# A change to a kernel

A Trainium2 kernel in Tile for eight cores. Each change is traced through the code before it is run; then its result is given, and at the end why.

## The inputs

From the reference program:

~~~python
D_MODEL = 1024
BATCH = 1
SEQ = 512
DEPTH = 2
GRID_W = 64
CTX_LEN = 256
N_EVEN = (DEPTH + 1) // 2
N_ODD = DEPTH // 2
HEAD_DIM = 64
ATT_HEADS = D_MODEL // (2 * HEAD_DIM)
KV_HEADS = ATT_HEADS // 4
Q_DIM = ATT_HEADS * HEAD_DIM
KV_DIM = KV_HEADS * HEAD_DIM
ATT_COLS = Q_DIM + 2 * KV_DIM
WINDOW = 128
BLOCK = 128
SPAN = BLOCK + 2 * WINDOW
AXIS_DIM = HEAD_DIM // 2
ROPE_BASE = 10000.0
RWKV_N = 64
RWKV_HEADS = D_MODEL // (2 * RWKV_N)
RWKV_DIM = RWKV_HEADS * RWKV_N
DECAY_LORA = 64
ICLR_LORA = 64
GATE_LORA = 128
RWKV_COLS = 3 * RWKV_DIM + DECAY_LORA + ICLR_LORA + GATE_LORA
RWKV_SPLITS = [RWKV_DIM, 2 * RWKV_DIM, 3 * RWKV_DIM,
               3 * RWKV_DIM + DECAY_LORA, 3 * RWKV_DIM + DECAY_LORA + ICLR_LORA]
IN_COLS = ATT_COLS + RWKV_COLS
FOURIER_GROUPS = 4
D_FF = 4 * D_MODEL
N_MOD = 6
NORM_EPS = 1e-6
GN_EPS = 64e-5
NEG_INF = -1e30
kernel_name = "hybrid_swa_rwkv7_fnet_dit"
~~~

The reference program's inputs, by name, type and shape, before any split over the cores:

~~~text
x: bfloat16 [1, 512, 1024]
c: bfloat16 [1, 1024]
ctx: bfloat16 [1, 256, 1024]
c_ctx: bfloat16 [1024]
ada_w: bfloat16 [2, 1024, 6144]
ada_b: bfloat16 [2, 6144]
norm1_g: bfloat16 [2, 1024]
norm2_g: bfloat16 [2, 1024]
mix_w_in: bfloat16 [1, 1024, 2560]
mix_w_out: bfloat16 [1, 1024, 1024]
attn_sink: bfloat16 [1, 8]
shift_mu_prev: bfloat16 [1, 1792]
shift_mu_next: bfloat16 [1, 1792]
decay_w0: bfloat16 [1, 2, 512]
decay_w2: bfloat16 [1, 2, 64, 512]
iclr_a0: bfloat16 [1, 2, 512]
iclr_a2: bfloat16 [1, 2, 64, 512]
gate_g2: bfloat16 [1, 128, 512]
key_kk: bfloat16 [1, 512]
key_ka: bfloat16 [1, 512]
bonus_rk: bfloat16 [1, 8, 64]
lnx_g: bfloat16 [1, 512]
lnx_b: bfloat16 [1, 512]
fourier_w_out: bfloat16 [1, 1024, 1024]
mlp_w1: bfloat16 [2, 1024, 4096]
mlp_w2: bfloat16 [2, 4096, 1024]
final_g: bfloat16 [1024]
~~~

## The kernel

This version passes the check below. Parts that the changes do not touch are left out, as marked.

~~~python
import math
from contextlib import ExitStack
import numpy as np
import ml_dtypes
import concourse.bass as bass
import concourse.tile as tile
from concourse import mybir
from concourse.kernels.custom_comms.mesh import (
    tile_mesh_allgather_device,
    tile_mesh_alltoall_device,
)
BF = mybir.dt.bfloat16
F32 = mybir.dt.float32
ALU = mybir.AluOpType
AF = mybir.ActivationFunctionType
AX = mybir.AxisListType
ALL = ("core_a", "core_b", "hbm")
G8 = [list(range(8))]
NEG = -1.0e30
PIECES = ((0, 16), (16, 32), (48, 16))
def input_shard_spec():
    return {
# ... lines 23 to 40 left out
def _consts():
# ... lines 42 to 56 left out
    cols["negi4"] = np.tile(fold(-eye), (1, 4))
# ... lines 58 to 116 left out
def bc(ap, n):
    return ap.unsqueeze(len(ap.shape)).to_broadcast([*ap.shape, n])
def bcm(ap, n):
    a = ap.unsqueeze(1)
    return a.to_broadcast([ap.shape[0], n, *ap.shape[1:]])
# ... lines 122 to 136 left out
def _body(tc, nc, ins, outs, pid, off, cb_d, cf_d, ct_d, cc_d, psp, top):
    v, s, g, pe = nc.vector, nc.scalar, nc.gpsimd, nc.tensor
    def pool(st, name):
        return st.enter_context(tc.sbuf_pool(name=name, bufs=1, reuse_waits="tile"))
# ... lines 141 to 145 left out
    def T(name, shape, dt=F32, tag=None, bufs=None):
        if tag:
            return cur[0].tile(shape, dt, name=name, tag=tag, bufs=bufs)
        return cur[0].tile(shape, dt, name=name)
    def TP(name, shape, dt=F32):
        return poolP.tile(shape, dt, name=name)
    def TM(name, shape, dt=F32, tag=None, bufs=None):
        if tag:
            return poolM.tile(shape, dt, name=name, tag=tag, bufs=bufs)
        return poolM.tile(shape, dt, name=name)
    def poolZ_tile(name, shape, dt=F32):
        return poolZ.tile(shape, dt, name=name)
    def F7(name):
        return poolM.tile([128, 768], F32, name=name, tag="f7", bufs=5)
    def PS(shape, dt=F32):
        return psp.tile(shape, dt, name="ps", tag="ps", bufs=5)
    def PA(shape, dt=F32):
        return psp.tile(shape, dt, name="pa", tag="pa", bufs=3)
    def mm(out, lhsT, rhs, start=True, stop=True):
        return pe.matmul(out, lhsT, rhs, start=start, stop=stop, skip_group_check=True)
    junk = poolP.tile([128, 512], BF, name="junk")
    v.memset(junk[:], 0.0)
    def busy(n, cols=512, after=None):
        ps = PA([128, cols])
        with ExitStack() as st:
            if after is not None:
                st.enter_context(tc.issue_after(after.ins))
            for _ in range(n):
                last = mm(ps[:], junk[:, 0:128], junk[:, 0:cols])
        return last
# ... lines 176 to 179 left out
    W = poolZ_tile("W", [128, 8, 384], BF)
    WA = TM("WA", [128, 8, 128], BF)
    WG = TM("WG", [128, 8, 128], BF)
    hT = TM("hT", [128, 8, 768], BF)
# ... lines 184 to 189 left out
    for P in range(6):
        if P == 2:
            CB = T("CB", list(cb_d.shape), BF)
# ... lines 193 to 196 left out
    def cst(name):
        a, b = off[name]
        return CB[:, a:b]
    ident, ones, blk1 = cst("ident"), cst("ones"), cst("blk1")
# ... lines 201 to 225 left out
    CF = T("CF", list(cf_d.shape), F32)
    sy.dma_start(out=CF[:, 0:8], in_=cf_d[:, 0:8])
    fA, fN, fS, _, _, eps12, epsg = (CF[:, j : j + 1] for j in range(7))
    COS, SIN = CF[:, 8:520], CF[:, 520:1032]
    NV = 17
    wo = T("wo", [128, 8, 1024], BF)
    fw = T("fw", [128, 8, 128], BF)
    CC = T("CC", [128, 2, 2, 256], BF)
    w1, w2 = [None, None], [None, None]
    def load_mlp(l):
        w1[l] = T(f"w1_{l}", [128, 8, 512], BF)
        w2[l] = T(f"w2_{l}", [128, 4, 1024], BF)
        s1 = ins["mlp_w1"][l].rearrange("(k p) f -> p k f", p=128)
        s2_ = ins["mlp_w2"][l].rearrange("(f p) d -> p f d", p=128)
        for h in range(2):
            sy.dma_start(out=w1[l][:, 4 * h : 4 * h + 4], in_=s1[:, 4 * h : 4 * h + 4])
        for h in range(2):
            sy.dma_start(out=w2[l][:, 2 * h : 2 * h + 2], in_=s2_[:, 2 * h : 2 * h + 2])
    warm = TP("warm", [128, 1])
# ... lines 245 to 247 left out
    epsn = epst[:]
# ... lines 249 to 258 left out
    for j in range(16):
        last_m0 = mm(m0[:, j, :], aw[0][:, j * 128 : (j + 1) * 128], sil[:])
    busy(7, after=last_m0)
    m0s = poolZ_tile("m0s", [128, 32])
    v.tensor_copy(m0s[:], m0[:].rearrange("p a b -> p (a b)"))
# ... lines 264 to 272 left out
    def sumsq(P, c0_, c1_, j, act):
        if act:
            s.activation(sq[:, c0_:c1_], xin[:, P, c0_:c1_], AF.Square, scale=1.0 / 32, accum_out=msq[:, j : j + 1])
        else:
            v.tensor_tensor_reduce(sq2[:, c0_:c1_], xin[:, P, c0_:c1_], xin[:, P, c0_:c1_], 1.0 / 1024, 0.0, ALU.mult, ALU.add, msq[:, j : j + 1])
    pts = [(PS if k < 5 else PA)([128, 6, 128], BF) for k in range(8)]
    for pp in range(3):
        P0, P1 = 2 * pp, 2 * pp + 1
        sumsq(P0, 0, 1024, P0, pp == 2)
        if pp < 2:
            sumsq(P1, 0, 1024, P1, True)
        else:
            sumsq(P1, 0, 640, P1, True)
            sumsq(P1, 640, 1024, 6, False)
            v.tensor_tensor(msq[:, 5:6], msq[:, 5:6], msq[:, 6:7], op=ALU.add)
        s.activation(ri[:, P0 : P1 + 1], msq[:, P0 : P1 + 1], AF.Sqrt, bias=epsn)
        v.reciprocal(ri[:, P0 : P1 + 1], ri[:, P0 : P1 + 1])
        for P in (P0, P1):
            v.tensor_scalar(xin[:, P], xin[:, P], ri[:, P : P + 1], None, op0=ALU.mult)
            for k in range(8):
                pe.transpose(pts[k][:, P, :], xin[:, P, k * 128 : (k + 1) * 128], ident)
    s.copy(gv[:, 0:16], pv[:, 0:16])
    s.copy(ab[:], pv[:, 16:112])
    v.tensor_copy(W[:, 0, 320:321], m0g[:, 0, 0:1])
    kvo = (pid // 4) * 64
    sy.dma_start(out=W[:, :, 320:384], in_=wsrc[:, :, bass.ds(1792 + pid * 64, 64)])
    sy.dma_start(out=W[:, :, 256:320], in_=wsrc[:, :, bass.ds(640 + kvo, 64)])
    sy.dma_start(out=WG[:], in_=wsrc[:, :, 2432:2560])
    sy.dma_start(out=WA[:, :, 0:64], in_=wsrc[:, :, bass.ds(pid * 64, 64)])
    sy.dma_start(out=WA[:, :, 64:128], in_=wsrc[:, :, bass.ds(512 + kvo, 64)])
# ... lines 303 to 307 left out
    sy.dma_start(out=sink[:], in_=ins["attn_sink"][0:1, 0:1].to_broadcast([128, 1]))
    g2 = T("g2", [128, 64], BF)
    sy.dma_start(out=g2[:], in_=ins["gate_g2"][0])
    grow2 = TM("grow2", [24, 128], BF)
    sy.dma_start(out=grow2[0:16, :], in_=ins["norm2_g"].rearrange("l (k p) -> (l k) p", p=128))
# ... lines 313 to 327 left out
    for k in range(8):
        xv = pts[k][:].rearrange("p a b -> p (a b)")
        if k % 3:
            v.tensor_scalar(hT[:, k, 256:768], xv[:, 256:768], sc1[:, k, 0:1], mod0[:, k, 0:1], op0=ALU.mult, op1=ALU.add)
            v.tensor_scalar(hT[:, k, 0:256], xv[:, 0:256], sc1[:, k, 1:2], mod0[:, k, 1:2], op0=ALU.mult, op1=ALU.add)
        else:
            s.activation(hT[:, k, 256:768], xv[:, 256:768], AF.Identity, scale=sc1[:, k, 0:1], bias=mod0[:, k, 0:1])
            s.activation(hT[:, k, 0:256], xv[:, 0:256], AF.Identity, scale=sc1[:, k, 1:2], bias=mod0[:, k, 1:2])
    s.activation(warm[:], hT[:, 7, 0:1], AF.Sigmoid)
    if True:
        sgw = TM("sgw", [128, 12, 66])
# ... lines 339 to 342 left out
        GT = TM("GT", [128, 12, 128], BF)
        g.memset(GT[:], 0.0)
        QA = TM("QA", [128, 512], BF)
        KA = TM("KA", [128, 769], BF)
# ... lines 347 to 350 left out
        RT = TM("RT", [128, 2, 4, 128], BF)
        g.memset(RT[:], 0.0)
        SS = TM("SS", [128, 12, 64], BF)
        g.memset(SS[:, 0:2], 0.0)
    psk = TM("psk", [1, 512], BF)
    pv = PA([128, NV])
    for h in range(2):
        mm(pv[64 * h : 64 * h + 64, :], rows[:], CB[0:23, off["sel"][0] + NV * h : off["sel"][0] + NV * h + NV])
    vc = T("vc", [128, NV])
    v.tensor_copy(vc[:], pv[:])
    v.memset(vc[0:64, 2:3], 0.0)
    v.memset(vc[0:64, 5:6], 0.0)
    c0 = T("c0", [128, 5])
    v.tensor_tensor(c0[:, 0:3], vc[:, 0:3], vc[:, 3:6], op=ALU.add)
    v.tensor_tensor(c0[:, 3:5], vc[:, 6:8], vc[:, 8:10], op=ALU.add)
    v.tensor_scalar(c0[:], c0[:], -1.0, 1.0, op0=ALU.mult, op1=ALU.add)
    hv = T("hv", [128, 1])
    v.tensor_scalar(hv[:], vc[:, 11:12], -0.5, 1.0, op0=ALU.mult, op1=ALU.add)
    vch = T("vch", [128, 3])
    v.tensor_scalar(vch[:, 0:1], vc[:, 16:17], 0.5, None, op0=ALU.mult)
    v.tensor_scalar(vch[:, 1:3], vc[:, 10:12], 0.5, None, op0=ALU.mult)
    def zmm(c, lo, hi):
        ps = PS([128, hi - lo])
        for k in range(8):
            mm(ps[:], (WA[:, k] if c == 0 else WG[:, k] if c == 640 else W[:, k, c - 128 : c]), hT[:, k, lo:hi], start=k == 0, stop=k == 7)
        return ps
    CTX = ((0, 256), (256, 768))
    dg = TM("dg", [128, 15, 128], BF)
    g.memset(dg[64:128, 3:6], 0.0)
    g.memset(dg[0:64, 6:9], 0.0)
    for i, col in enumerate((c0[:, 3:4], vc[:, 6:7], vc[:, 8:9])):
        v.tensor_scalar(dg[:, i], ident, col, None, op0=ALU.mult)
    idd = ident[0:64, 0:64].unsqueeze(1).to_broadcast([64, 2, 64]), ident[64:128, 64:128].unsqueeze(1).to_broadcast([64, 2, 64])
    for i, cols_ in ((3, (c0[:, 1:2], vc[:, 1:2], vc[:, 4:5])), (6, (c0[:, 0:1], vc[:, 0:1], vc[:, 3:4]))):
        hp = slice(0, 64) if i == 3 else slice(64, 128)
        for j, col in enumerate(cols_):
            (v if i == 3 else g).tensor_scalar(dg[hp, i + j].rearrange("p (a n) -> p a n", a=2), idd[i // 6], col[hp], None, op0=ALU.mult)
    for i, col in enumerate((c0[:, 2:3], vc[:, 2:3], vc[:, 5:6], c0[:, 4:5], vc[:, 7:8], vc[:, 9:10])):
        g.tensor_scalar(dg[:, 9 + i], ident, col, None, op0=ALU.mult)
    def raw(c, lo, hi, o):
        ps = zmm(c, lo, hi)
        s.copy(o[:, lo:hi], ps[:])
    def shift_pe(zb, lo, hi, i):
        n = hi - lo
        ps = PS([128, n])
        mm(ps[:], dg[:, i], zb[:, lo:hi], stop=False)
        mm(ps[:, 1:n], dg[:, i + 1], zb[:, lo : hi - 1], start=False, stop=False)
        mm(ps[:, 0 : n - 1], dg[:, i + 2], zb[:, lo + 1 : hi], start=False, stop=True)
        return ps
    zlb = poolZ_tile("zlb", [128, 768], BF)
# ... lines 401 to 404 left out
    v.tensor_copy(zlb[:, 0:256], ps[0][:])
    s.copy(zlb[:, 256:768], ps[1][:])
    for lo, hi in CTX:
        ps = shift_pe(zlb, lo, hi, 0)
        s.activation(th[0:64, lo:hi], ps[0:64], AF.Tanh)
        v.tensor_copy(th[64:128, lo:hi], ps[64:128])
    zRb = TM("zRb", [128, 768], BF)
# ... lines 412 to 414 left out
    for lo, hi in CTX:
        ps = PA([128, hi - lo])
        mm(ps[:], lor[0:64, :], th[0:64, lo:hi])
        p64 = ps[:].rearrange("p (c t) -> p c t", t=64)
        s.activation(sgw[0:64, lo // 64 : hi // 64, 1:65], p64[0:64], AF.Sigmoid, bias=vc[0:64, 15:16])
        s.activation(sgw[64:128, lo // 64 : hi // 64, 2:66], p64[64:128], AF.Sigmoid, bias=vc[64:128, 15:16])
        ps = (PS if lo else PA)([128, hi - lo])
        last_lor = mm(ps[:], lor[64:128, :], th[64:128, lo:hi])
        pss_.append((ps, lo, hi))
    s.activation(warm[64:128], sgw[64:128, 11, 65:66], AF.Exp)
    with tc.issue_after(last_lor.ins):
        ps = zmm(128, 256, 768)
    v.tensor_copy(zRb[:, 256:768], ps[:])
    for lo, hi in CTX:
        v.tensor_copy(k2[:, lo:hi], shift_pe(zRb, lo, hi, 3)[:])
    D = TM("D", [128, 12, 66])
    for ca, cb_ in ((0, 4), (4, 12)):
        fl = lambda a: a[:, ca:cb_].rearrange("p c t -> p (c t)")
        v.tensor_tensor_scan(fl(D[:]), fl(rst[:]), fl(sgw[:]), 0.0, op0=ALU.mult, op1=ALU.add)
    kkb = TM("kkb", [64, 1], BF)
    v.tensor_copy(kkb[:], vc[0:64, 10:11])
    ksq = TM("ksq", [64, 768], BF)
    v.scalar_tensor_tensor(ksq[:], k2[0:64], vc[0:64, 10:11], k2[0:64], op0=ALU.mult, op1=ALU.mult)
    bb = F7("bb")
    eK = F7("eK")
    eI = F7("eI")
    eR = poolM.tile([128, 512], F32, name="eR", tag="f7", bufs=5)
    c64 = lambda a: a.rearrange("p (c t) -> p c t", t=64)
    s.activation(c64(eK[0:64, :]), D[0:64, :, 0:64], AF.Exp, scale=fA[0:64])
    s.activation(c64(eK[64:128, :]), D[64:128, :, 2:66], AF.Exp, scale=fA[64:128])
    for ps, lo, hi in pss_:
        s.activation(sa[:, lo:hi], ps[:], AF.Tanh, bias=vch[:, 0:1], scale=0.5)
    s.activation(c64(eI[:]), D[:, :, 1:65], AF.Exp, scale=fN)
    KR = TM("KR", [128, 6, 256], BF)
    p2 = lambda a: a.rearrange("p (c t) -> p c t", t=128)
    Bc = TM("Bc", [128, 768], BF)
    v.scalar_tensor_tensor(KR[:, :, 0:128], p2(k2[:]), vc[:, 10:11], p2(eK[:]), op0=ALU.mult, op1=ALU.mult)
    v.scalar_tensor_tensor(bb[:], sa[:], 1.0, k2[:], op0=ALU.add, op1=ALU.mult)
    v.scalar_tensor_tensor(Bc[:], bb[:], vch[:, 1:2], eI[:], op0=ALU.mult, op1=ALU.mult)
    ps = PA([128, 6])
    for P in range(6):
        mm(ps[:, P : P + 1], ksq[:, P * 128 : P * 128 + 128], kkb[:])
    n2 = TM("n2", [128, 6])
    v.tensor_scalar(n2[:], ps[:], eps12, None, op0=ALU.add)
    v.reciprocal(n2[:], n2[:])
    nn2 = TM("nn2", [128, 6])
    v.tensor_scalar(nn2[:], n2[:], -1.0, None, op0=ALU.mult)
    def uid(P, d):
        return d * 6 + P
    EP = [slice(0, 64), slice(64, 128)]
    gmc = cst("gm").rearrange("p (d a n) -> p d a n", d=2, a=2)
    MN = TM("MN", [128, 2, 6, 64], BF)
    MR = TM("MR", [128, 2, 4, 64], BF)
    for d in range(2):
        g.tensor_tensor(MN[:, d], bcm(gmc[:, d, 0], 6), bc(n2[:], 64), op=ALU.mult)
    Kd = TM("Kd", [128, 768], BF)
    Lt = TM("Lt", [128, 12, 64], BF)
    L2 = TM("L2", [128, 12, 64], BF)
    negi4 = cst("negi4").rearrange("p (a n) -> p a n", a=4)
    def gram(out, lhs, roff, d, p0, mask, PX, u0):
        n = 6 - p0
        ps = PX([128, n, 64])
        for P in range(p0, 6):
            for e in range(2):
                o_ = roff + 64 * e
                mm(ps[EP[e], P - p0], lhs[EP[d], P * 128 + 64 * e : P * 128 + 64 * e + 64], KR[EP[d], P, o_ : o_ + 64])
        v.tensor_tensor(out[:, u0 : u0 + n], ps[:], mask, op=ALU.mult)
    for d in range(2):
        gram(Lt, Bc, 0, d, 0, MN[:, d], PA, 6 * d)
    for d in range(2):
        v.tensor_tensor(L2[:, 6 * d : 6 * d + 6], Lt[:, 6 * d : 6 * d + 6], bcm(negi4[:, 0], 6), op=ALU.add)
    for d in range(2):
        g.tensor_tensor(MR[:, d], bcm(gmc[:, d, 1], 4), bc(nn2[:, 2:6], 64), op=ALU.mult)
    zVb = TM("zVb", [128, 768], BF)
    zGb = TM("zGb", [128, 768], BF)
    zvb = TM("zvb", [128, 768], BF)
    sgt = TM("sgt", [128, 512])
    zA = TM("zA", [128, 768], BF)
    with tc.issue_after(last_lor.ins):
        for lo, hi in CTX:
            raw(384, lo, hi, zVb)
        for lo, hi in CTX:
            raw(0, lo, hi, zA)
    s.activation(c64(eR[:]), D[:, 4:12, 1:65], AF.Exp, scale=fA)
    hi_ = slice(64, 128)
    rk = TM("rk", [128, 512], BF)
    def shift_v():
        for lo, hi in CTX:
            s.copy(zvb[:, lo:hi], shift_pe(zVb, lo, hi, 9)[:])
    def shift_r():
        ps = shift_pe(zRb, 256, 768, 6)
        v.tensor_tensor(KR[:, 2:6, 128:256], p2(ps[:]), p2(eR[:]), op=ALU.mult)
        v.scalar_tensor_tensor(rk[hi_], ps[hi_], vc[hi_, 12:13], k2[hi_, 256:768], op0=ALU.mult, op1=ALU.mult)
    def shift_g():
        s.activation(sgt[:], shift_pe(zGb, 256, 768, 12)[:], AF.Tanh, scale=0.5)
    def after(i, f):
        with tc.issue_after(i.ins):
            f()
    edt = TM("edt", [128, 12])
    s.activation(edt[:], D[:, :, 65], AF.Exp, scale=fS)
    ed = TM("ed", [128, 12])
    g.memset(ed[:, 11:12], 1.0)
    kd = F7("kd")
    g.tensor_scalar(kd[:], sa[:], vch[:, 2:3], hv[:], op0=ALU.mult, op1=ALU.add)
    stZ.close()
    stS = ExitStack()
    cur[0] = pool(stS, "S")
    lev = cst("lev").rearrange("p (l d n) -> p l d n", l=6, d=2)
    Tc, Ttc, Wms = [None] * 3, [None] * 3, [None] * 3
    GD = [(0, 0, 0, 0), (0, 0, 1, 1), (1, 1, 1, 1)]
    def level_w(b):
        for gi in range(3):
            ps = (PS if b else PA)([128, 4, 64])
            for j in range(4):
                u = 4 * gi + j
                for ep in EP:
                    if b == 0:
                        mm(ps[ep, j], Lt[ep, u], ident[ep, ep], start=j == 0, stop=False)
                    else:
                        last = mm(ps[ep, j], L2[ep, u], Tc[gi][ep, j])
            if b == 0:
                for ep in EP:
                    last = mm(ps[ep], ident[ep, ep], negi4[ep], start=False, stop=True)
            Wm = T(f"Wm{gi}{b}", [128, 4, 64], BF, tag=f"Wm{gi}", bufs=2)
            if gi != 1:
                v.tensor_tensor(Wm[:], ps[:], bcm(lev[:, b, gi // 2], 4), op=ALU.mult)
            else:
                v.tensor_tensor(Wm[:].rearrange("p (d a) n -> p d a n", d=2), ps[:].rearrange("p (d a) n -> p d a n", d=2),
                                lev[:, b].unsqueeze(2).to_broadcast([128, 2, 2, 64]), op=ALU.mult)
            Wms[gi] = Wm
        return last
    def level_t(b):
        Tn = [None] * 3
        if 0 < b < 5:
            for gi in range(3):
                ps = PS([128, 4, 64])
                for j in range(4):
                    for ep in EP:
                        mm(ps[ep, j], Ttc[gi][ep, j], Wms[gi][ep, j])
                Tn[gi] = T(f"Tn{gi}{b}", [128, 4, 64], BF, tag=f"Tn{gi}", bufs=2)
                s.copy(Tn[gi][:], ps[:])
        for gi in range(3):
            ps = PS([128, 4, 64])
            for j in range(4):
                for ep in EP:
                    last = mm(ps[ep, j], Wms[gi][ep, j], ident[ep, ep] if b == 0 else Ttc[gi][ep, j])
            Ttn = T(f"Tt{gi}{b}", [128, 4, 64], BF, tag=f"Tt{gi}", bufs=2)
            if (b + gi) % 3 == 1 and b:
                v.tensor_copy(Ttn[:], ps[:])
            else:
                s.copy(Ttn[:], ps[:])
            Tc[gi], Ttc[gi] = (Wms[gi] if b == 0 else Tn[gi]), Ttn
        return last
    lo_ = slice(0, 64)
    mge, mle = cst("mge"), cst("mle")
    qk = T("qk", [128, 512], BF)
# ... lines 571 to 575 left out
    def rotary():
        pr = PA([128, 512])
        mm(pr[:], cst("rot"), zA[:, 256:768])
        t1 = poolM.tile([128, 512], F32, name="t1", tag="f7", bufs=5)
        t2 = poolM.tile([128, 512], F32, name="t2", tag="f7", bufs=5)
        g.tensor_tensor(t1[:], zA[:, 256:768], COS, op=ALU.mult)
        v.tensor_tensor(t2[:], pr[:], SIN, op=ALU.mult)
        v.tensor_tensor(qk[:], t1[:], t2[:], op=ALU.add)
    def keys():
        ps = PA([64, 256])
        mm(ps[:], cst("shift"), zA[:, 0:256])
        s.copy(KA[lo_, 0:256], ps[:])
        ps = PA([64, 512])
        mm(ps[:], cst("shift"), qk[:])
        s.copy(KA[lo_, 256:768], ps[:])
    def row_max(b):
        q = qk[lo_, b * 128 : (b + 1) * 128]
        kb0, kb1 = max(b - 1, 0), min(b + 1, 3)
        ps = PA([128, 384])
        n = (kb1 - kb0 + 1) * 128
        mm(ps[:, 0:n], q, KA[lo_, 256 + kb0 * 128 : 256 + (kb1 + 1) * 128], stop=False)
        if b > 0:
            mm(ps[:, 0:128], ident, mle, start=False, stop=b == 3)
        if b < 3:
            mm(ps[:, n - 128 : n], ident, mge, start=False, stop=True)
        v.tensor_reduce(mx[:, b, 0:1], ps[:, 0:n], axis=AX.X, op=ALU.max)
        ps = PA([128, 256])
        mm(ps[:], q, KA[lo_, 0:256])
        v.tensor_reduce(mx[:, b, 1:2], ps[:], axis=AX.X, op=ALU.max)
    def max_rows():
        mxx = T("mxx", [128, 4])
        v.tensor_tensor(mxx[:], mx[:, :, 0], mx[:, :, 1], op=ALU.max)
        v.tensor_scalar(ngm[:], mxx[:], sk8[:], -1.0, op0=ALU.max, op1=ALU.mult)
        pr = PA([128, 512])
        for b in range(4):
            mm(pr[64:65, b * 128 : (b + 1) * 128], ngm[:, b : b + 1], ident)
        s.copy(QA[64:65, :], pr[64:65, :])
    pl = T("pl", [128, 4, 384], BF)
    pcx = T("pcx", [128, 2, 512], BF)
    def scores_part(i):
        if i < 4:
            kb = i
            b0, b1 = max(kb - 1, 0), min(kb + 1, 3)
            n = (b1 - b0 + 1) * 128
            ps = PA([128, 384])
            mm(ps[:, 0:n], KA[0:97, 256 + kb * 128 : 384 + kb * 128], QA[0:97, b0 * 128 : (b1 + 1) * 128], stop=False)
            if kb > 0:
                mm(ps[:, 0:128], ident, mle, start=False, stop=kb == 3)
            if kb < 3:
                mm(ps[:, n - 128 : n], ident, mge, start=False, stop=True)
            s.activation(pl[:, kb, 0:n], ps[:, 0:n], AF.Exp, scale=0.125)
        elif i < 6:
            j = i - 4
            ps = PA([128, 512])
            mm(ps[:], KA[0:97, j * 128 : (j + 1) * 128], QA[0:97, :])
            s.activation(pcx[:, j], ps[:], AF.Exp, scale=0.125)
        else:
            ps = PA([1, 512])
            mm(ps[:], KA[0:97, 768:769], QA[0:97, :])
            s.activation(psk[0:1, :], ps[:], AF.Exp, scale=0.125)
    def weighted():
        po = PA([128, 4, 65])
        for b in range(4):
            qs = slice(b * 128, (b + 1) * 128)
            for j in range(2):
                mm(po[:, b], pcx[:, j, qs], Vt[:, j, 0, :], start=j == 0, stop=False)
            mm(po[:, b, 64:65], psk[0:1, qs], ones[0:1, 0:1], start=False, stop=False)
            kbs = [kb for kb in (b - 1, b, b + 1) if 0 <= kb < 4]
            for kb in kbs:
                o_ = (b - max(kb - 1, 0)) * 128
                last = mm(po[:, b], pl[:, kb, o_ : o_ + 128], Vt[:, 2 + kb, 0, :], start=False, stop=kb == kbs[-1])
        return po
    Vt = TM("Vt", [128, 6, 2, 65], BF)
# ... lines 649 to 654 left out
    def transposed(src, each):
        for h in range(3):
            ps = PA([128, 2, 128], BF)
            for q in range(2):
                pe.transpose(ps[:, q, :], src(2 * h + q), ident)
            each(h, ps)
    def rh_evac(h, ps):
        dst = RHu[:].rearrange("p (d a) n -> p d a n", d=2)[:, :, 2 * h : 2 * h + 2, 0:64]
        s.copy(dst, ps[:].rearrange("p q (d n) -> p d q n", d=2))
    def bn_evac(h, ps):
        for q in range(2):
            s.activation(Bn[:, 2 * h + q], ps[:, q], AF.Identity, scale=nn2[:, 2 * h + q : 2 * h + q + 1])
    m1s = [TP("m1sa", [128, 32]), TP("m1sb", [128, 48])]
    m1g = [TP("m1ga", [128, 8, 32]), TP("m1gb", [128, 8, 48])]
    def m1_part(i):
        m1 = PA([128, 16])
        for j in range(16):
            last = mm(m1[:, j : j + 1], aw[i + 1][:, j * 128 : (j + 1) * 128], sil[:, 0:1])
        o = m1s[0][:, 16 * i : 16 * i + 16] if i < 2 else m1s[1][:, 16 * i - 32 : 16 * i - 16]
        if i < 4:
            s.copy(o, m1[:])
            return last, None
        return last, (o, m1[:])
    def m1_gather(i):
        tile_mesh_allgather_device(tc, m1g[i][:], m1s[i][:], "R p f -> S p R f", replica_groups=G8, stream=next(streams))
    def readout_grams():
        for d in range(2):
            gram(Gr[:, :, 0], Bc, 128, d, 2, MR[:, d], PA, 4 * d)
        for d in range(2):
            gram(Gr[:, :, 1], Kd, 128, d, 2, bcm(gmc[:, d, 1], 4), PA, 4 * d)
    def readout_ps(e):
        ps = PS([128, 4, 64])
        for P in range(2, 6):
            for d in range(2):
                mm(ps[EP[d], P - 2], WU[EP[e], uid(P, d), 0:64], Gr[EP[e], 4 * d + P - 2, 0])
        return ps
    def readout_rt(ps, e, d):
        v.tensor_tensor(RT[EP[d], d, :, EP[e]], ps[EP[d]], KR[EP[d], 2:6, 128 + 64 * e : 192 + 64 * e], op=ALU.add)
    def readout_py(py, P):
        for d in range(2):
            for e in range(2):
                mm(py[EP[e], P - 2], Gr[EP[e], 4 * d + P - 2, 1], Vt[EP[e], P, 1, 0:64], start=P == 2 and d == 0, stop=False)
                mm(py[EP[e], P - 2], Gr[EP[e], 4 * d + P - 2, 0], WU[EP[e], uid(P, d), 64:128], start=False, stop=False)
    l_ = level_w(0)
    l_ = level_t(0)
    l_ = level_w(1)
    transposed(lambda P: KR[:, P, 0:128], rh_evac)
    l_ = level_t(1)
    g.tensor_tensor(kd[:], kd[:], k2[:], op=ALU.mult)
    last_kd = g.tensor_tensor(Kd[:], kd[:], eI[:], op=ALU.mult)
    with tc.issue_after(last_kd.ins):
        g.tensor_copy(ed[0:64, 0:11], edt[0:64, 0:11])
        for i in range(11):
            c_ = [2, 1, 0, 11, 10, 9, 8, 7, 6, 5, 4][i]
            g.tensor_copy(ed[64:128, i : i + 1], edt[64:128, c_ : c_ + 1])
    after(l_, shift_v)
    rotary()
    g.tensor_copy(QA[lo_], qk[lo_])
    l_ = level_w(2)
    keys()
    after(l_, lambda: raw(640, 256, 512, zGb))
    l_ = level_t(2)
    after(l_, shift_r)
    transposed(lambda P: zvb[:, P * 128 : (P + 1) * 128], lambda h, ps: s.copy(Vt[:, 2 * h : 2 * h + 2, :, 0:64], ps[:].rearrange("p q (a n) -> p q a n", a=2)))
    row_max(0)
    row_max(1)
    l_ = level_w(3)
    for d in range(2):
        gram(Ak, Kd, 0, d, 0, bcm(gmc[:, d, 0], 6), PS, 6 * d)
    after(l_, lambda: raw(640, 512, 768, zGb))
    l_ = level_t(3)
    row_max(2)
    row_max(3)
    m1_part(0)
    after(l_, shift_g)
    sgb = T("sgb", [128, 512], BF)
    g.tensor_scalar(sgb[:], sgt[:], 0.5, 0.5, op0=ALU.mult, op1=ALU.add)
    l_ = level_w(4)
    transposed(lambda P: Bc[:, P * 128 : (P + 1) * 128], bn_evac)
    transposed(lambda P: Kd[:, P * 128 : (P + 1) * 128], lambda h, ps: s.copy(Kt[:, 2 * h : 2 * h + 2], ps[:]))
    unit = [(P, d) for d in range(2) for P in range(6)]
    for gi in range(3):
        ps = PA([128, 4, 64])
        for j in range(4):
            u = 4 * gi + j
            for ep in EP:
                mm(ps[ep, j], Ak[ep, u], Vt[ep, unit[u][0], 1, 0:64])
        s.copy(RHu[:, 4 * gi : 4 * gi + 4, 64:128], ps[:])
    l_ = level_t(4)
    max_rows()
    m1_part(1)
    m1_gather(0)
    level_w(5)
    readout_grams()
    level_t(5)
    WU = T("WU", [128, 12, 128], BF)
    for gi in range(3):
        ps = PS([128, 4, 128])
        for j in range(4):
            for ep in EP:
                mm(ps[ep, j], Ttc[gi][ep, j], RHu[ep, 4 * gi + j])
        (v.tensor_copy if gi == 1 else s.copy)(WU[:, 4 * gi : 4 * gi + 4], ps[:])
    Hs = poolM.tile([128, 12, 64], F32, name="Hs", tag="f7", bufs=5)
    slotR = [1, 0, 5, 4, 3, 2]
    for e in range(2):
        ep = slice(64 * e, 64 * e + 64)
        i64 = ident[ep, ep]
        for d in range(2):
            dp = slice(64 * d, 64 * d + 64)
            par = e if d == 0 else 1 - e
            pg = PS([128, 6, 64])
            ph = PS([128, 6, 64])
            for P in range(6):
                j, u = (P if d == 0 else slotR[P]), uid(P, d)
                mm(pg[dp, j], WU[ep, u, 0:64], Bn[ep, P, dp], stop=False)
                mm(pg[dp, j], i64, i64, start=False, stop=True)
                mm(ph[dp, j], Bn[ep, P, dp], WU[ep, u, 64:128], stop=False)
                mm(ph[dp, j], Kt[ep, P, dp], Vt[ep, P, 1, 0:64], start=False, stop=True)
            s.copy(GT[dp].rearrange("p (a b) n -> p a b n", b=2)[:, :, par, 64 * d : 64 * d + 64], pg[dp])
            edv = ed[dp].rearrange("p (a b) -> p a b", b=2)[:, :, par]
            v.tensor_tensor(Hs[dp].rearrange("p (a b) n -> p a b n", b=2)[:, :, par, :], ph[dp], bc(edv, 64), op=ALU.mult)
    WCS = TP("WCS", [128, 8, 256], BF)
    def fourier_weights(i):
        q, m = i // 2, i % 2
        ps = PA([128, 2, 128])
        for w in range(2):
            for kk_ in range(2):
                last = mm(ps[:, w], CC[:, w, kk_, m * 128 : (m + 1) * 128], fw[:, 2 * q + kk_, :], start=kk_ == 0, stop=kk_ == 1)
        s.copy(WCS[:, i, :], ps[:].rearrange("p a b -> p (a b)"))
        return last
    md = TP("md", [128, 80])
    def md_part(i):
        a_, n_ = (0, 32) if i == 0 else (32, 48)
        v.tensor_reduce(md[:, a_ : a_ + n_], m1g[i][:].rearrange("p r f -> p f r"), axis=AX.X, op=ALU.add)
        v.tensor_tensor(md[:, a_ : a_ + n_], md[:, a_ : a_ + n_], ab[:, 16 + a_ : 16 + a_ + n_], op=ALU.add)
    def sc_part(nm, a, gq):
        t_ = TP(nm, [128, 8])
        v.scalar_tensor_tensor(t_[:], md[:, a : a + 8], 1.0, gv[:, gq : gq + 8], op0=ALU.add, op1=ALU.mult)
        return t_[:]
    gt1 = [md[:, 0:8], md[:, 48:56]]
    sh2 = [md[:, 8:16], md[:, 56:64]]
    gt2 = [md[:, 24:32], md[:, 72:80]]
    sh11 = md[:, 32:40]
    def mult8(nm, a_, b_):
        o = TP(nm, [128, 8])
        v.tensor_tensor(o[:], a_, b_, op=ALU.mult)
        return o[:]
    one = TP("one", [1, 1])
    v.memset(one[:], 1.0)
    gfin = gv[:, 32:40]
    shb = TP("shb", [128, 3, 8], BF)
    pv = PA([128, 24], BF)
    pe.transpose(pv[:], grow2[:], ident[0:24, 0:24])
    s.copy(gv[:, 16:40], pv[:])
    rps = [readout_ps(e) for e in range(2)]
    busy(4)
    v.tensor_copy(SS[:, 1], Hs[:, 0])
    py = PA([128, 4, 64])
    bo = T("bo", [128, 512])
    Gs = T("Gs", [128, 512])
    Bs = T("Bs", [128, 512], BF)
    pb = {}
    def bonus_mm():
        pb[0] = PS([128, 512])
        mm(pb[0][hi_], blk1[hi_, 64:128], rk[hi_])
    def gate_mm():
        pb[1] = PS([128, 512])
        mm(pb[1][hi_], g2[:], sgb[:])
    def bonus(h):
        hc = slice(256 * h, 256 * h + 256)
        v.tensor_tensor(bo[hi_, hc], pb[0][hi_, hc], zvb[hi_, 256 + 256 * h : 512 + 256 * h], op=ALU.mult)
    def bias(h):
        hc = slice(256 * h, 256 * h + 256)
        v.scalar_tensor_tensor(Bs[hi_, hc], bo[hi_, hc], vc[hi_, 14:15], pb[1][hi_, hc], op0=ALU.add, op1=ALU.mult)
    vfill = {1 + 2 * e + d: (lambda e=e, d=d: readout_rt(rps[e], e, d)) for e in range(2) for d in range(2)}
    for h in range(2):
        vfill[5 + h] = lambda h=h: bonus(h)
        vfill[7 + h] = lambda h=h: bias(h)
    early = {}
    def early_scales():
        early["s20"] = sc_part("s20", 16, 16)
        early["gs0"] = mult8("gs0", gt1[0], early["s20"])
        v.tensor_copy(shb[:, 0], sh2[0])
    pfill = {i: [lambda i=i: scores_part(i - 1)] for i in range(1, 8)}
    pfill[3].append(bonus_mm)
    for i in range(4, 8):
        pfill[i].append(lambda i=i: readout_py(py, i - 2))
    pfill[5].append(gate_mm)
    for i in range(8, 11):
        pfill[i] = [lambda: busy(2, 256)]
    vfill[9] = lambda: md_part(0)
    vfill[10] = early_scales
    for i in range(1, 11):
        ps = PS([128, 64])
        step = mm(ps[:], GT[:, i], SS[:, i])
        upd = v.scalar_tensor_tensor(SS[:, i + 1], ps[:], ed[:, i : i + 1], Hs[:, i], op0=ALU.mult, op1=ALU.add)
        with tc.issue_after(step.ins):
            for f in pfill[i]:
                f()
        if i in vfill:
            with tc.issue_after(upd.ins):
                vfill[i]()
    s.activation(warm[0:1], psk[0:1, 0:1], AF.Sqrt, scale=0.0, bias=epsn[0:1])
    s.activation(Gs[hi_], pb[1][hi_], AF.Identity, scale=vc[hi_, 13:14])
    def shift_bias(l):
        ps = PA([128, 4])
        for f in range(4):
            for k in range(8):
                mm(ps[:, f : f + 1], w1[l][:, k, f * 128 : (f + 1) * 128], shb[:, l, k : k + 1], start=k == 0, stop=k == 7)
        o = TP(f"sb{l}", [128, 4])
        v.tensor_copy(o[:], ps[:])
        return o
    for P in range(2, 6):
        for e in range(2):
            j = 2 * (P - 2) + e
            es = slice(64 * e, 64 * e + 64)
            mm(py[es, P - 2], RT[:, 0, P - 2, es], SS[:, 4 + j], start=False, stop=False)
            last_py = mm(py[es, P - 2], RT[:, 1, P - 2, es], SS[:, 11 - j], start=False, stop=True)
    cat = T("cat", [128, 512], BF)
    with tc.issue_after(last_py.ins):
        po = weighted()
    busy(2, after=last_py)
    bst = T("bst", [128, 4, 6])
    mv = T("mv", [128, 4, 2])
    for P in range(4):
        v.bn_stats(bst[:, P], py[:, P])
    for P in range(4):
        v.bn_aggr(mv[:, P], bst[:, P])
    yc = T("yc", [128, 4, 64])
    v.tensor_tensor(yc[:], py[:], bc(mv[:, :, 0], 64), op=ALU.subtract)
    sd = T("sd", [128, 4])
    s.activation(sd[:], mv[:, :, 1], AF.Sqrt, bias=epsg)
    v.reciprocal(sd[:], sd[:])
    yt = T("yt", [128, 4, 64], BF)
    last_yt = v.tensor_tensor(yt[:], yc[:], bc(sd[:], 64), op=ALU.mult)
    pty = PS([128, 512], BF)
    for P in range(4):
        last_gn = pe.transpose(pty[hi_, P * 128 : (P + 1) * 128], yt[:, P], ident)
    with tc.issue_after(last_yt.ins):
        rz = T("rz", [128, 4])
        v.reciprocal(rz[:], po[:, :, 64])
        ao = T("ao", [128, 4, 64], BF)
        v.tensor_tensor(ao[:], po[:, :, 0:64], bc(rz[:], 64), op=ALU.mult)
        pto = PA([64, 512], BF)
        for b in range(4):
            pe.transpose(pto[:, b * 128 : (b + 1) * 128], ao[:, b], ident)
        s.copy(cat[lo_], pto[:])
    yg = T("yg", [128, 512], BF)
    v.tensor_tensor(yg[hi_], pty[hi_], Gs[hi_], op=ALU.mult)
    last_cat = v.tensor_tensor(cat[hi_], yg[hi_], Bs[hi_], op=ALU.add)
    rec = TP("rec", [128, 8, 64], BF)
    tile_mesh_alltoall_device(tc, rec[:], cat[:].rearrange("p (r t) -> p r t", r=8), replica_groups=G8, stream=next(streams))
    xT = TP("xT", [128, 512])
    pt = PA([128, 8, 64], BF)
    for k in range(8):
        pe.transpose(pt[:, k, :], xo[:, k * 128 : (k + 1) * 128], ident[0:64, 0:64])
    s.copy(xT[:], pt[:].rearrange("p k t -> p (k t)"))
    s20 = early["s20"]
    gs = [early["gs0"]]
    with tc.issue_after(last_gn.ins):
        sb0 = shift_bias(0)
    with tc.issue_after(last_gn.ins):
        for i in range(4):
            fourier_weights(i)
    stS.close()
    stM.close()
    cur[0] = pool(top, "Q")
    CT = T("CT", [128, 2, 4, 512], BF)
    sy.dma_start(out=CT[:], in_=ct_d[:, :, :].rearrange("w (k p) n -> p w k n", p=128))
    load_mlp(1)
    def k3(ap):
        return ap.rearrange("p (k t) -> p k t", k=8)
    roots = []
    def rsqrt(x_, nm, n, pre=None):
        q_ = T(nm + "q", [128, 8, n], BF)
# ... lines 930 to 936 left out
        r_ = T(nm + "r", [128, n])
        roots.append(s.activation(r_[:], ps[:], AF.Sqrt, bias=epsn))
        v.reciprocal(r_[:], r_[:])
        return r_, last
    def gather_h(nm, hs, n, kmajor=False):
        if kmajor:
            hg = T(nm, [128, 8, 8, n], BF)
            tile_mesh_allgather_device(tc, hg[:], hs, "R p k t -> S p k R t", replica_groups=G8, stream=next(streams))
        else:
            hg = T(nm, [128, 8, 8, n], BF)
            tile_mesh_allgather_device(tc, hg[:].rearrange("p r k t -> p r (k t)"), hs.rearrange("p k t -> p (k t)"), "R p f -> S p R f", replica_groups=G8, stream=next(streams))
        return hg
    def gather_r(nm, r_, n):
        rg = T(nm, [128, 8, n])
        tile_mesh_allgather_device(tc, rg[:], r_, "R p f -> S p R f", replica_groups=G8, stream=next(streams))
        return rg
    def pc(ap, h):
        o, n = PIECES[h]
        return ap[:, :, o : o + n]
    def w1_part(l, h, hg, rgp, sb):
        n = PIECES[h][1]
        N = 8 * n
        A = 512 // N
        nm = f"ml{l}{h}"
        hid = T(nm + "hid", [128, 4, N], BF, f"hid{h}", 1)
        for fp in range(4 // A):
            ps = PS([128, A, N])
            for a_ in range(A):
                f = A * fp + a_
# ... lines 966 to 970 left out
            for a_ in range(A):
                f = A * fp + a_
                s.activation(rl[:, a_], nr[:, a_], AF.Relu, bias=sb[:, f : f + 1])
            last = v.tensor_tensor(hid[:, A * fp : A * fp + A], rl[:], rl[:], op=ALU.mult)
        return hid, last
    def w2_part(l, h, hid):
        n = PIECES[h][1]
        N = 8 * n
        A = 512 // N
        nm = f"ml{l}{h}"
        snd = T(nm + "snd", [128, 8, 8, n], BF, f"snd{h}", 1)
        pss = [PS([128, A, N]) for _ in range(8 // A)]
        for fp in range(1 if h == 2 else 2):
            for d in range(8):
# ... lines 985 to 987 left out
        for q in range(8 // A):
# ... lines 989 to 992 left out
            else:
                for a_ in range(A):
                    k = A * q + a_
                    s.activation(snd[:, :, k, :], src[:, a_], AF.Identity, scale=gate[:, k : k + 1])
        rcv = T(nm + "rcv", [128, 8, N], BF)
        tile_mesh_alltoall_device(tc, rcv[:], snd[:].rearrange("p r k t -> p r (k t)"), replica_groups=G8, stream=next(streams))
# ... lines 999 to 1015 left out
    def total(rcv, n):
        ps = PA([128, 8, n])
        for r in range(8):
            last = mm(ps[:].rearrange("p a b -> p (a b)"), ident, rcv[:, r], start=r == 0, stop=r == 7)
        return ps[:], last
    def totals(rcv, last, stage, between):
        with tc.issue_after(last.ins):
            ps1, last = total(rcv[1], PIECES[1][1])
        last = between(last)
        last = busy(1, after=last)
        with tc.issue_after(last.ins):
            ps2, last = total(rcv[2], PIECES[2][1])
        last = stage(1, ps1, last)
        last = busy(2, after=last)
        return stage(2, ps2, last)
    sx0 = T("sx0", [128, 512])
    v.tensor_tensor(k3(sx0[:]), k3(xT[:]), bc(s20, 64), op=ALU.mult)
    ps = PS([128, 512])
    for d in range(8):
        for r in range(8):
            last_wo = mm(ps[:, d * 64 : (d + 1) * 64], wo[:, r, d * 128 : (d + 1) * 128], rec[:, r], start=r == 0, stop=r == 7)
    with tc.issue_after(last_wo.ins):
        for i in range(4, 8):
            last_f = fourier_weights(i)
    last_b = busy(2, after=last_f)
    with tc.issue_after(last_b.ins):
        for i in (2, 3, 4):
            last_b, m1p = m1_part(i)
    last_b = busy(2, after=last_b)
    y0 = k3(ps[:])
    hg0 = []
    x0 = T("x0", [128, 8, 64])
    last_hs = None
    for h in (0, 1, 3, 2):
        with ExitStack() as st:
# ... lines 1051 to 1061 left out
            last_hs = v.tensor_tensor(hs[:], t1_[:], pc(k3(sx0[:]), h), op=ALU.add)
        hg0.append(gather_h(f"hg0{h}", hs[:], n))
    rg0 = gather_r("rg0", rsqrt(x0[:], "st0", 64, last_b)[0][:], 64)
    with tc.issue_after(last_hs.ins):
        v.tensor_copy(*m1p)
    m1_gather(1)
    late = {}
    def late_scales(after):
        with tc.issue_after(after.ins):
            md_part(1)
            late["s21"] = sc_part("s21", 64, 24)
            late["s11"] = sc_part("s11", 40, 8)
            v.tensor_copy(gown[:], md[:, bass.ds(48 + pid, 1)])
            v.tensor_copy(shb[:, 1], sh2[1])
            v.tensor_scalar(shb[:, 2], sh11, math.sqrt(512.0), None, op0=ALU.mult)
    gown = TP("gown", [128, 1])
    x1 = T("x1", [128, 8, 64])
    U = T("U", [128, 4, 256], BF)
    CS = T("CS", [128, 4])
    g1 = [None] * 3
    ups = []
    def u_part(h, j):
        hk = g1[h][0][:].rearrange("p k r t -> p k (r t)")
        ps = PS([128, 256])
        for k in range(8):
            last = mm(ps[:], hk[:, k, 128 * j : 128 * j + 128], WCS[:, k, :], start=k == 0, stop=k == 7)
        ups.append((ps, last, h, j))
        return last
    def u_evac(ut, last):
        ps, _, h, j = ups[ut]
        rk_ = g1[h][1][:].rearrange("p r t -> p (r t)")
        pc_ = PA([128, 1])
        with tc.issue_after(last.ins):
            last = mm(pc_[:], rk_[0:1, 128 * j : 128 * j + 128], one[:])
        v.tensor_copy(CS[:, ut : ut + 1], pc_[:])
        s.activation(U[:, ut], ps[:], AF.Identity, scale=CS[:, ut : ut + 1])
        return last
    def stage1(h, ps, pre=None):
        o, n = PIECES[h]
        s11 = late["s11"]
        v.tensor_tensor(pc(x1[:], h), ps, pc(x0[:], h), op=ALU.add)
        hs = T(f"st1{h}h", [128, 8, n], BF)
        v.tensor_tensor(hs[:], pc(x1[:], h), bc(s11, n), op=ALU.mult)
        hg = gather_h(f"hg1{h}", hs[:], n, True)
        r_, last = rsqrt(pc(x1[:], h), f"st1{h}", n, pre)
        g1[h] = (hg, gather_r(f"rg1{h}", r_[:], n))
        return last
    rcv, last_w2 = mlp(0, hg0, [pc(rg0[:], h) for h in range(3)], sb0, lambda ps: stage1(0, ps), late_scales)
    s21 = late["s21"]
    yps = PS([128, 512])
    def u_first(last):
        with tc.issue_after(last.ins):
            for j in range(PIECES[0][1] // 16):
                last = u_part(0, j)
            for k in range(8):
                last = mm(yps[:, 0:1], WCS[:, k, 0:128], shb[:, 2, k : k + 1], start=k == 0, stop=False)
        for ut in range(len(ups)):
            last = u_evac(ut, last)
        return last
    def ct_part(t_, last):
        with tc.issue_after(last.ins):
            for w in range(2):
                last = mm(yps[:], U[:, t_, w * 128 : (w + 1) * 128], CT[:, w, t_, :], start=False, stop=t_ == 3 and w == 1)
        return last
    def u_next(h, j, last):
        with tc.issue_after(last.ins):
            return u_part(h, j)
# ... lines 1129 to 1169 left out
    def stage3(h, ps, pre=None):
        o, n = PIECES[h]
        x3 = T(f"x3{h}", [128, 8, n])
        v.tensor_tensor(x3[:], ps, pc(x2[:], h), op=ALU.add)
        ob = T(f"ob{h}", [128, 8, n], BF)
        v.tensor_tensor(ob[:], x3[:], bc(gfin, n), op=ALU.mult)
        og = gather_h(f"og{h}", ob[:], n, True)
        r_, last = rsqrt(x3[:], f"st3{h}", n, pre)
        ogs[h] = (og, gather_r(f"rg3{h}", r_[:], n))
        return last
    rcv, last = mlp(1, hg2, [pc(rg2[:], h) for h in range(3)], sb1, lambda ps: stage3(0, ps))
    def store(h, c, ot, eng):
        o, n = PIECES[h]
        nr_ = 128 // n
        dst = outs[0][0].rearrange("(r t) f -> r t f", t=64)[nr_ * c : nr_ * c + nr_, o : o + n, :]
        eng.dma_start(out=dst, in_=ot[:])
# ... lines 1186 to 1212 left out
    def first_rows(last):
        last, ots = flip([(0, 0)], last)
        early_out.extend(ots)
        return last
# ... lines 1217 to 1227 left out
~~~

## The check

Each version is built for the chip and then run in the instruction-level simulator with its race detector on. The run must end, and the outputs must be finite and agree with the reference within bounds. A version can fail by a data race, a semaphore race, a deadlock, NaN or inf, wrong values, a read of memory that it has not written, or a refusal by the build. The simulator fills memory that was never written with NaN and refuses most reads of bytes that still belong to an earlier tile. Tile gives a tile its slot at its first write; tiles of one tag take their slots in the order in which the code first writes them, while other ready work may be reordered; a deadlock over slots is found when the kernel is built. The race detector takes semaphore waits and drains, with what follows from them, as order. Queue order serves between TensorE's matmuls and transposes, except in the row-tile case below; on another engine it does not order a compute instruction's write after an earlier compute instruction's read, whatever the distance. It also counts as data races, when nothing orders them, two engines on one PSUM bank and 32-partition quadrant, reads included; two matmuls from different row tiles of one tiling mode into one bank and quadrant; and two Pool instructions in which different Q7 cores both read or both write the same 16 partitions, the cores being counted from each operand's start partition. A wait on an engine's compute instruction covers its earlier compute instructions. Most reads of SBUF or PSUM bytes last written under another tensor's name are refused, padding included.

## Change 1, to the kernel above

~~~diff
--- before.py
+++ after.py
@@ -488,7 +488,7 @@
     zVb = TM("zVb", [128, 768], BF)
     zGb = TM("zGb", [128, 768], BF)
     zvb = TM("zvb", [128, 768], BF)
-    sgt = TM("sgt", [128, 512])
+    sgt = TM("sgt", [128, 512], BF)
     zA = TM("zA", [128, 768], BF)
     with tc.issue_after(last_lor.ins):
         for lo, hi in CTX:
@@ -505,8 +505,6 @@
         ps = shift_pe(zRb, 256, 768, 6)
         v.tensor_tensor(KR[:, 2:6, 128:256], p2(ps[:]), p2(eR[:]), op=ALU.mult)
         v.scalar_tensor_tensor(rk[hi_], ps[hi_], vc[hi_, 12:13], k2[hi_, 256:768], op0=ALU.mult, op1=ALU.mult)
-    def shift_g():
-        s.activation(sgt[:], shift_pe(zGb, 256, 768, 12)[:], AF.Tanh, scale=0.5)
     def after(i, f):
         with tc.issue_after(i.ins):
             f()
@@ -712,7 +710,6 @@
     g.tensor_copy(QA[lo_], qk[lo_])
     l_ = level_w(2)
     keys()
-    after(l_, lambda: raw(640, 256, 512, zGb))
     l_ = level_t(2)
     after(l_, shift_r)
     transposed(lambda P: zvb[:, P * 128 : (P + 1) * 128], lambda h, ps: s.copy(Vt[:, 2 * h : 2 * h + 2, :, 0:64], ps[:].rearrange("p q (a n) -> p q a n", a=2)))
@@ -721,14 +718,16 @@
     l_ = level_w(3)
     for d in range(2):
         gram(Ak, Kd, 0, d, 0, bcm(gmc[:, d, 0], 6), PS, 6 * d)
-    after(l_, lambda: raw(640, 512, 768, zGb))
     l_ = level_t(3)
     row_max(2)
     row_max(3)
     m1_part(0)
-    after(l_, shift_g)
-    sgb = T("sgb", [128, 512], BF)
-    g.tensor_scalar(sgb[:], sgt[:], 0.5, 0.5, op0=ALU.mult, op1=ALU.add)
+    gps = PA([128, 1])
+    mm(gps[hi_], g2[:], ones[:, 0:1])
+    gsc = T("gsc", [128, 3])
+    v.tensor_scalar(gsc[hi_, 0:1], gps[hi_], 0.5, None, op0=ALU.mult)
+    v.tensor_tensor(gsc[hi_, 1:2], gsc[hi_, 0:1], vc[hi_, 13:14], op=ALU.mult)
+    v.tensor_scalar(gsc[hi_, 2:3], vc[hi_, 13:14], 0.5, None, op0=ALU.mult)
     l_ = level_w(4)
     transposed(lambda P: Bc[:, P * 128 : (P + 1) * 128], bn_evac)
     transposed(lambda P: Kd[:, P * 128 : (P + 1) * 128], lambda h, ps: s.copy(Kt[:, 2 * h : 2 * h + 2], ps[:]))
@@ -807,7 +806,7 @@
     pe.transpose(pv[:], grow2[:], ident[0:24, 0:24])
     s.copy(gv[:, 16:40], pv[:])
     rps = [readout_ps(e) for e in range(2)]
-    busy(4)
+    raw(640, 256, 512, zGb)
     v.tensor_copy(SS[:, 1], Hs[:, 0])
     py = PA([128, 4, 64])
     bo = T("bo", [128, 512])
@@ -817,33 +816,51 @@
     def bonus_mm():
         pb[0] = PS([128, 512])
         mm(pb[0][hi_], blk1[hi_, 64:128], rk[hi_])
+    def gate_raw(ka, kb):
+        if ka == 0:
+            pb["z"] = PS([128, 256])
+        for k in range(ka, kb):
+            mm(pb["z"][:], WG[:, k], hT[:, k, 512:768], start=k == 0, stop=k == 7)
+        if kb == 8:
+            s.copy(zGb[:, 512:768], pb["z"][:])
+    def gate_shift(j):
+        if j == 0:
+            pb["s"] = PS([128, 512])
+            mm(pb["s"][:], dg[:, 12], zGb[:, 256:768], stop=False)
+        elif j == 1:
+            mm(pb["s"][:, 1:512], dg[:, 13], zGb[:, 256:767], start=False, stop=False)
+        else:
+            mm(pb["s"][:, 0:511], dg[:, 14], zGb[:, 257:768], start=False, stop=True)
+            s.activation(sgt[:], pb["s"][:], AF.Tanh, scale=0.5)
+            s.activation(warm[0:1], psk[0:1, 0:1], AF.Sqrt, scale=0.0, bias=epsn[0:1])
     def gate_mm():
         pb[1] = PS([128, 512])
-        mm(pb[1][hi_], g2[:], sgb[:])
+        mm(pb[1][hi_], g2[:], sgt[:])
+        pgS = T("pgS", [128, 512])
+        s.activation(pgS[hi_], pb[1][hi_], AF.Identity, scale=0.5, bias=gsc[hi_, 0:1])
+        g.scalar_tensor_tensor(Bs[hi_], bo[hi_], vc[hi_, 14:15], pgS[hi_], op0=ALU.add, op1=ALU.mult)
     def bonus(h):
         hc = slice(256 * h, 256 * h + 256)
         v.tensor_tensor(bo[hi_, hc], pb[0][hi_, hc], zvb[hi_, 256 + 256 * h : 512 + 256 * h], op=ALU.mult)
-    def bias(h):
-        hc = slice(256 * h, 256 * h + 256)
-        v.scalar_tensor_tensor(Bs[hi_, hc], bo[hi_, hc], vc[hi_, 14:15], pb[1][hi_, hc], op0=ALU.add, op1=ALU.mult)
     vfill = {1 + 2 * e + d: (lambda e=e, d=d: readout_rt(rps[e], e, d)) for e in range(2) for d in range(2)}
     for h in range(2):
         vfill[5 + h] = lambda h=h: bonus(h)
-        vfill[7 + h] = lambda h=h: bias(h)
     early = {}
     def early_scales():
         early["s20"] = sc_part("s20", 16, 16)
         early["gs0"] = mult8("gs0", gt1[0], early["s20"])
         v.tensor_copy(shb[:, 0], sh2[0])
-    pfill = {i: [lambda i=i: scores_part(i - 1)] for i in range(1, 8)}
-    pfill[3].append(bonus_mm)
-    for i in range(4, 8):
-        pfill[i].append(lambda i=i: readout_py(py, i - 2))
-    pfill[5].append(gate_mm)
-    for i in range(8, 11):
-        pfill[i] = [lambda: busy(2, 256)]
-    vfill[9] = lambda: md_part(0)
-    vfill[10] = early_scales
+    pfill = {i: [lambda i=i: scores_part(i - 1)] if i < 8 else [] for i in range(1, 11)}
+    for i, (ka, kb) in enumerate(((0, 3), (3, 5), (5, 7), (7, 8))):
+        pfill[i + 1].append(lambda ka=ka, kb=kb: gate_raw(ka, kb))
+    pfill[4].append(bonus_mm)
+    pfill[5].append(lambda: readout_py(py, 2))
+    for j in range(3):
+        pfill[6 + j].append(lambda j=j: gate_shift(j))
+        pfill[8 + j].append(lambda j=j: readout_py(py, 3 + j))
+    pfill[10].append(gate_mm)
+    vfill[7] = lambda: md_part(0)
+    vfill[8] = early_scales
     for i in range(1, 11):
         ps = PS([128, 64])
         step = mm(ps[:], GT[:, i], SS[:, i])
@@ -854,8 +871,6 @@
         if i in vfill:
             with tc.issue_after(upd.ins):
                 vfill[i]()
-    s.activation(warm[0:1], psk[0:1, 0:1], AF.Sqrt, scale=0.0, bias=epsn[0:1])
-    s.activation(Gs[hi_], pb[1][hi_], AF.Identity, scale=vc[hi_, 13:14])
     def shift_bias(l):
         ps = PA([128, 4])
         for f in range(4):
@@ -884,6 +899,7 @@
     v.tensor_tensor(yc[:], py[:], bc(mv[:, :, 0], 64), op=ALU.subtract)
     sd = T("sd", [128, 4])
     s.activation(sd[:], mv[:, :, 1], AF.Sqrt, bias=epsg)
+    s.activation(Gs[hi_], pb[1][hi_], AF.Identity, scale=gsc[hi_, 2:3], bias=gsc[hi_, 1:2])
     v.reciprocal(sd[:], sd[:])
     yt = T("yt", [128, 4, 64], BF)
     last_yt = v.tensor_tensor(yt[:], yc[:], bc(sd[:], 64), op=ALU.mult)
~~~

### Trace

1. The hunks, in the diff's order.
 - `sgt` in pool M: F32 becomes BF, 2048 to 1024 bytes per partition.
 - `shift_g` goes.
 - The early `raw(640, 256, 512, zGb)`, `raw(640, 512, 768, zGb)` and `after(l_, shift_g)` go, with `sgb` and its Pool op. New: `gps` (tag "pa", 3 buffers) and `gsc` [128,3] in pool S.
 - `busy(4)` becomes `raw(640, 256, 512, zGb)` (tag "ps", 5 buffers).
 - New `gate_raw`, `gate_shift`, and a wider `gate_mm` with `pgS` [128,512] F32 and a Pool `scalar_tensor_tensor` into `Bs`; `bias` goes.
 - `pfill` and `vfill` are rescheduled.
 - The `warm` Sqrt moves into `gate_shift(2)`; `Gs` moves after `sd`, with new scale and bias.

2. Is the algebra the same? The old gate was g2ᵀ(0.5·t + 0.5), with t the tanh. `gsc[:,0]` is 0.5·g2ᵀ·1. `pgS` is 0.5·pb[1] + gsc0, the same gate, and `Bs` is (bo + vc14)·pgS, as before. `Gs` = pb[1]·(0.5·vc13) + gsc0·vc13 = vc13·gate. The scales are columns 2 and 1, matching the three writes to `gsc`. The result agrees up to rounding, since `sgt` is now rounded to BF where `sgb` was.

3. Does `ones[:, 0:1]` hold 1.0 on all 128 rows? `cst` returns `CB[:, a:b]`, so the row count is that of CB, and `weighted` adds the sink through `ones[0:1, 0:1]`, which fixes row 0 as 1. The other rows are in `_consts`, left out. Nothing printed contradicts the name.

4. `gps` operands: lhsT `g2[:]` [128,64], rhs [128,1], output `gps[hi_]` [64,1] at partition 64, the form that `mm(pb[1][hi_], g2[:], ...)` also takes. Only `gps[hi_]` is read, and that half is written. `g2` is filled by `sy.dma_start(out=g2[:], ...)` much earlier. `gsc` columns are read only on `hi_`, after their writes; `vc` is written on all rows by `v.tensor_copy(vc[:], pv[:])`. Each VectorE op has at most one PSUM input. Closed.

5. Who writes `zGb` before the shift? `raw` writes columns 256:512 before the loop; `gate_raw` with (0,3), (3,5), (5,7), (7,8) runs k=0..7 once over steps 1 to 4, start at k=0, stop at k=7, and copies 512:768 at kb=8. `gate_shift(0)` comes at step 6 and reads 256:768. Taps 13 and 14 read 256:767 and 257:768 into columns 1:512 and 0:511, exactly `shift_pe(zGb, 256, 768, 12)`. The sources `hT`, `WG` and `dg` are `TM` tiles, and `stM.close()` comes after the loop. W, which lay in the closed Z pool, is not read for c=640. Closed by the `WG[:, k] if c == 640` branch and by `gate_raw` naming `WG`.

6. Can tag "ps" deadlock? First writes run: rps0, rps1, raw, ps1, z, ps2, ps3, ps4, pb0, ps5, ps6, s, ps7, ... A strict rotation would give ps2 the slot of rps0, which is released only by `vfill[2]`, behind upd 2, which reads ps2: a cycle. Slots come from a free pool, however, so the test is the number live.
 - Step 1: rps0, rps1, ps1, z, four live once the raw copy ends.
 - Step 2: ps1 is released by upd 1; rps0, rps1, ps2, z at most.
 - Step 4: rps1, z, ps4, pb0.
 - Step 6: pb0, ps6, s.
 - Step 10: ps10, pb1.
 
 Five suffice throughout, and no release in the list stands behind a first write needing the slot. Strict rotation is also not what the passing code shows: there first writes run rps0, rps1, ps1, ps2, ps3, pb0, ps4, and ps4 would need the slot of rps1, which is released only by `vfill[4]`, behind upd 4, which reads ps4. No cycle.

7. Tag "pa": `py` is first written in `pfill[5]` after `scores_part(4)`'s tile. Then `scores_part(5)` and `scores_part(6)` each hold one tile that its Exp releases; two live at a time beside `py` fits three. After the loop `po` joins `py`, and `pto` follows. `gps` is released by the first `gsc` op, before `transposed` needs its tiles. Closed.

8. Loop indices by hand. `pfill[1..7]` holds `scores_part(0..6)`; 8 to 10 start as empty lists. `readout_py` runs P=2 at step 5 and P=3,4,5 at steps 8, 9, 10, all before the final RT matmuls. The start flag falls only at P=2, d=0, once for each e in its own quadrants; the other `py` matmuls pass `start=False`, which adds where the has_written bit is set and overwrites where it is clear. `pb["z"]` and `pb["s"]` groups stay open across steps, but each PSUM tile has its own bank, so no `first_mm` of another tile clears them; the Trainium skill's page on PSUM limits the zero region to one bank. Closed.

9. VectorE fills: `vfill[5]` and `vfill[6]` multiply `pb[0]`, which `bonus_mm` writes in `pfill[4]`. `vfill[7]` reads `m1g[0]`, gathered before the loop. `vfill[8]` uses `md`, from step 7, and `gv[:, 16:40]`, copied before the loop. `gate_mm` at step 10 reads both halves of `bo`. Order is right in the text, and the dependencies follow from tile accesses.

10. `warm` in `gate_shift(2)` reads `psk[0:1, 0:1]`. `scores_part(6)` writes it at step 7, and the shift's last part is at step 8. With scale 0 the value is sqrt(eps), finite. Identity in `pgS` and `Gs` is, by the Trainium skill's page on ScalarE, in every table set. Closed.

11. Is the new Pool op legal? Its inputs `bo`, `pgS`, `vc` are SBUF, all starting at partition 64, and the output `Bs` too. The gate is taken out of PSUM by ScalarE first, so the ban on PSUM operands for GpSimd is met. Whether `scalar_tensor_tensor` exists on Pool: the Trainium skill does not say so directly. This stays a residual risk, without a printed line against it.

12. Q7 cores: the op starts at partition 64, so its cores differ from those of a full-height op. The last visible full-height Pool op is the write of `Kd`. The new op waits for `pgS`; that follows `pb[1]` and TensorE work behind the `Kd` reads, which wait for Pool's completion. The later `ed[64:128]` copies start at 64 as well; the `QA[lo_]` copy touches partitions 0 to 63. No unordered pair is visible; the removed full-height `sgb` op is no longer near.

13. `pb[1]` is read twice, both by ScalarE, in different places; TensorE wrote it before. Holding it until after `sd` keeps one PS slot while `pty` takes another, and `sd` depends only on `py`. `Gs` is written before `yg` reads it. No PSUM conflict or cycle.

14. Space: M falls by 1 KiB; S loses `sgb` (1 KiB) and gains `pgS` (2 KiB) and a few bytes. Net growth is tens of bytes; the total cannot be formed.

15. Weighing. No fault follows from a printed line. The riskiest new access is the Pool read of `pgS`, closed by its `s.activation(pgS[hi_], pb[1][hi_], ...)` evacuation to SBUF. The open items are the Pool form of the op and the unseen rows of `ones`. The forecast is a pass.

Verdict before the run: it passes the check (chance of passing: 80 in 100).

### Result

The version was refused by the build.

~~~text
ValueError: I-1767: Engine Pool is invalid for TensorScalarPtr instruction. Must be DVE. A scalar_tensor_tensor runs only on the Vector engine (DVE), and the compiler refuses the program. Use nc.vector.scalar_tensor_tensor
~~~

## Trying a fix

The message refuses a `TensorScalarPtr` instruction on engine Pool and says that a `scalar_tensor_tensor` runs only on DVE. Step 11 left this form open as a risk and did not settle it. The change put the only printed such call on `g` into `gate_mm`: `g.scalar_tensor_tensor(Bs[hi_], bo[hi_], vc[hi_, 14:15], pgS[hi_], ...)`. Every other printed call is on `v`, the removed `bias` included. The operands play no part in the refusal. A repair has to supply (bo + vc14)·pgS on a legal engine. VectorE does it in one instruction, with `bo`, `pgS` and `Bs` all starting at partition 64. A Pool `tensor_scalar` and `tensor_tensor` would also do, but would add a Pool pair and a rewrite of `bo`.

~~~diff
--- before.py
+++ after.py
@@ -839,5 +839,5 @@
         pgS = T("pgS", [128, 512])
         s.activation(pgS[hi_], pb[1][hi_], AF.Identity, scale=0.5, bias=gsc[hi_, 0:1])
-        g.scalar_tensor_tensor(Bs[hi_], bo[hi_], vc[hi_, 14:15], pgS[hi_], op0=ALU.add, op1=ALU.mult)
+        v.scalar_tensor_tensor(Bs[hi_], bo[hi_], vc[hi_, 14:15], pgS[hi_], op0=ALU.add, op1=ALU.mult)
     def bonus(h):
         hc = slice(256 * h, 256 * h + 256)
~~~

The call now names the engine that the message requires, and its inputs lie in SBUF. It waits for the ScalarE write of `pgS` and for both halves of `bo`; nothing that produces them waits for it, so no cycle arises. Space is unchanged. The refusal may have hidden another fault: the long-held PSUM tiles, the unseen rows of `ones`, or the total of pool S with `pgS`. The printed lines show none, so a pass is likely. Chance of passing: 84 in 100.

The patched version passed the check.

The run confirms that the call on `v` is accepted and that the rest of the change passes with it; the patched version was not run on a chip. The patch cures the fault for the check. It gives up one part of the change: the `Bs` formula goes back from Pool to VectorE, while `pgS` and the new schedule stay. The printed code shows no other place to mend.

## Why change 1 failed

Which engine may run an instruction is a rule apart from what its operands may be, and the build's message is where it comes from here. In the passing kernel `bias(h)` computed the same formula with `v.scalar_tensor_tensor(...)`, so the rule was met. Evacuating the gate to `pgS` meets the ban on PSUM operands for GpSimd, but it does not make a refused instruction legal.

On a chip. The build refuses this version, so no program exists and nothing reaches a chip.

The trace in hindsight. Step 11 asked the right question, whether `scalar_tensor_tensor` exists on Pool. It then left the matter as "a residual risk, without a printed line against it", and step 15 called the read of `pgS` the riskiest new access, closed by its evacuation. That evacuation answers only the PSUM rule and says nothing of the engine.

No printed line states the rule outright, but the code hinted at it: in the passing kernel every printed `scalar_tensor_tensor` is called on `v`, while the compute work on Pool uses `tensor_tensor`, `tensor_scalar`, `tensor_copy` and `memset`. A form new to an engine deserved more weight than a forecast of 80 gave it.

Step 6 counts rightly. At step 2 the tiles rps0, rps1, ps2 and z are four, since ps2's matmul waits for upd 1, the last reader of ps1. The pass of the patched version agrees with its conclusion that the tag has no cycle.

Step 12 is wrong to call the write of `Kd` the last visible full-height Pool op: `rotary()` comes later in the code and issues `g.tensor_tensor(t1[:], zA[:, 256:768], COS, op=ALU.mult)` on all 128 partitions. That op is ordered all the same, since VectorE reads `t1` to write `qk`, TensorE reads `qk` in `keys()`, and the write of `pgS` waits for later TensorE work.

To carry over. When a change moves an op to Pool, check that this very instruction is allowed there, apart from whether its operands are in SBUF: the build accepts `scalar_tensor_tensor` only on the Vector engine. An op form that the passing code never calls on that engine is a warning.
